# A change to a kernel

A Trainium2 kernel in raw Bass. Each change is traced through the code before it is run; then its result is given, and at the end why.

## The inputs

From the reference program:

~~~python
D_MODEL = 1024
BATCH = 1
SEQ = 256
DEPTH = 2
DEC_BATCH = 8
DEC_SEQ = 1
PAST_LEN = 256
PAGE_SIZE = 128
N_HEADS = 8
N_KV_HEADS = 2
HEAD_DIM = 64
GROUP = N_HEADS // N_KV_HEADS
Q_W = N_HEADS * HEAD_DIM
KV_W = N_KV_HEADS * HEAD_DIM
CMP_BLOCK = 32
CMP_STRIDE = 16
CMP_HIDDEN = 128
SEL_BLOCK = 64
N_SEL = 8
WINDOW = 512
Q_BLOCK = 128
ROPE_THETA = 10000.0
SSM_WIDTH = D_MODEL // 2
SSM_GROUP = 16
SSM_GROUPS = SSM_WIDTH // SSM_GROUP
SSM_STATE = 64
SSM_CHUNK = 128
D_FF = 11 * D_MODEL // 4
CONV_W = 3
PLE_DIM = 256
EPS = 1e-6
NEG_INF = -1e30
FORCE_SCORE = 1e9
SCALE = HEAD_DIM ** -0.5
SPLIT_SIZES = (Q_W, KV_W, KV_W, KV_W, KV_W, KV_W, KV_W, 3 * N_HEADS, SSM_WIDTH, D_MODEL, D_MODEL)
N_IN = sum(SPLIT_SIZES)
kernel_name = 'nsa_s5_hybrid_decode_step'
~~~

The reference program's inputs, by name, type and shape:

~~~text
x_prompt: float32 [1, 256, 1024]
x_sample: float32 [8, 1, 1024]
cache_cmp: float32 [2, 20, 128, 2, 2, 64]
cache_sel: float32 [2, 20, 128, 2, 2, 64]
cache_win: float32 [2, 8, 256, 2, 2, 64]
state_ssm_re: float32 [2, 8, 32, 64]
state_ssm_im: float32 [2, 8, 32, 64]
state_conv: float32 [2, 8, 2, 2816]
page_table: int32 [8, 2]
p_prompt: float32 [2, 1, 256, 256]
p_sample: float32 [2, 8, 1, 256]
g_attn: float32 [2, 1024]
w_in: float32 [2, 1024, 3864]
g_q: float32 [2, 64]
g_kc: float32 [2, 64]
g_ks: float32 [2, 64]
g_kw: float32 [2, 64]
cmp_wk1: float32 [2, 32, 64, 128]
cmp_pek: float32 [2, 32, 64]
cmp_wk2: float32 [2, 128, 64]
cmp_wv1: float32 [2, 32, 64, 128]
cmp_pev: float32 [2, 32, 64]
cmp_wv2: float32 [2, 128, 64]
ssm_a_re: float32 [2, 32, 64]
ssm_a_im: float32 [2, 32, 64]
ssm_log_dt: float32 [2, 32]
ssm_b_re: float32 [2, 32, 64, 16]
ssm_b_im: float32 [2, 32, 64, 16]
ssm_c_re: float32 [2, 32, 16, 64]
ssm_c_im: float32 [2, 32, 16, 64]
ssm_d: float32 [2, 32, 16]
w_a: float32 [2, 512, 1024]
w_glu1: float32 [2, 512, 1024]
w_glu2: float32 [2, 512, 1024]
w_o: float32 [2, 1024, 1024]
g_ffn: float32 [2, 1024]
w_up: float32 [2, 1024, 5632]
conv_w: float32 [2, 3, 2816]
conv_b: float32 [2, 2816]
w_down: float32 [2, 2816, 1024]
g_ple: float32 [2, 1024]
w_ple_gate: float32 [2, 1024, 1024]
w_ple: float32 [2, 256, 1024]
~~~

## The kernel

This version passes the check below. Parts that the changes do not touch are left out, as marked.

~~~python
from contextlib import ExitStack
import concourse.bass as bass
from concourse import mybir
F32 = mybir.dt.float32
I32 = mybir.dt.int32
ALU = mybir.AluOpType
ACT = mybir.ActivationFunctionType
AX = mybir.AxisListType.X
ds = bass.ds
P = 128
D, DEPTH, SEQ, NB = 1024, 2, 256, 8
NT = SEQ + NB
KD = D // P
H, KV, HD = 8, 2, 64
# ... lines 15 to 18 left out
SSMW, GC, NG, NS_ = 512, 16, 32, 64
ST = NG * NS_ // P
# ... lines 21 to 23 left out
FF = 2816
KF = FF // P
PLE = 256
# ... lines 27 to 40 left out
SLOTS = 5
# ... lines 42 to 44 left out
B_AT = (2, None)
SUM_AT = (0, 0)
# ... lines 47 to 53 stand in the diff
GATES_IN_HEADS = (1, 5, 9, 13)
ROOT_AT = (15, 15)
SQUARES_AT = ((13, 13), (12, 13))
PLAIN_UP = 2
PAIRS = KD // 2
HT = NT // 2
ACT_PRO, DVE_PRO = 4, 6
BANKS, ACT_BANKS = 3, 4
# ... lines 62 to 67 left out
def act_stages(L):
    own, coming = L == 0, L + 1 < DEPTH
    return offsets((
        ("qkv", 3 * len(QW_CHUNKS) + 2 * NB + 4 + 4 * own + 2 * len(GATES_AT[L])), ("pe", 1), ("states", 1),
        ("gates_rotary", 2), ("turn_qk", 8), ("cmp", 1), ("gate_cmp", 1), ("hidden", 2),
        ("v_cmp", 3), ("gate_softmax", 1), ("s_probs", 2), ("gate_out", 1), ("p_cmp", 1), ("s_out", 1), ("p_probs", 2 * H + len(GATES_IN_HEADS)), ("glu", KD), ("conv", 1),
        ("ple_in", 2), ("up", PLAIN_UP), ("gate_rows", 1), ("next_b", 4 * coming), ("ple", KD), ("ple_gate", KD)))
def dve_stages(L):
# ... lines 76 to 83 stand in the diff
V_BASE = [DVE_PRO + sum(V_SIZE[:L]) for L in range(DEPTH + 1)]
def act_jobs(L, stage, n=0):
    return A_BASE[L] + A_AT[L][stage] + n
# ... lines 87 to 97 stand in the diff
def caches_turned(L, s):
    j = 2 * s + 1 + LAG[L]
    return act_jobs(L, "qkv", qkv_jobs(L, j - 1) + (j < JOBS) + 1)
# ... lines 101 to 107 stand in the diff
    names = []
# ... lines 109 to 126 left out
V_LOADS = 16 * (NB * PAGES + 2)
# ... lines 128 to 133 stand in the diff
    ctx = ExitStack()
    with ctx:
        def sb(name, shape, dt=F32):
            return ctx.enter_context(nc.sbuf_tensor(name, shape, dt))
        def sem(name):
            return ctx.enter_context(nc.semaphore(name))
        ring = sb("ring", [P, SLOTS, SLOT])
        hT = sb("hT", [P, KD, NT])
# ... lines 142 to 146 left out
        sg = sb("sg", [P, 2, KD, NT])
# ... lines 148 to 218 left out
        zf = z[:].rearrange("p t n -> p (t n)")
# ... lines 220 to 223 left out
        down_out = uTf[:, HT:HT + 2 * NT].rearrange("p (r t) -> p r t", r=2)
# ... lines 225 to 230 stand in the diff
        sgf = sg[:].rearrange("p g k t -> p (g k t)")
        XS = sgf[:, 0:4 * PAIRS * HT].rearrange("p (j k t) -> p j k t", j=4, k=PAIRS)
# ... lines 233 to 239 left out
        pT = kall[:, FF + 3 * PLE:FF + 3 * PLE + 2 * NT].rearrange("p (k t) -> p k t", k=2)
# ... lines 241 to 270 left out
        cvT = PTf[:, 4 * NT + 10 * KF:4 * NT + 30 * KF].rearrange("p (t f) -> p t f", f=KF)
        ident = c_id[:]
        bankA = [ctx.enter_context(nc.psum_tensor(f"bank_act{i}", [P, 512], F32)) for i in range(ACT_BANKS)]
        banksV = ctx.enter_context(nc.psum_tensor("bank_dve", [P, BANKS, 512], F32))
        bankV = [banksV[:, i, :] for i in range(BANKS)]
# ... lines 276 to 279 left out
        weights_in = [sem(f"weights_in{i}") for i in range(SLOTS)]
        weights_used = sem("weights_used")
        act_ready, act_freed = sem("act_ready"), sem("act_freed")
        dve_ready, dve_freed = sem("dve_ready"), sem("dve_freed")
# ... lines 284 to 292 left out
        rows_out, cmp_out = sem("rows_out"), sem("cmp_out")
# ... lines 294 to 296 left out
        states_out, conv_out, y_out = sem("states_out"), sem("conv_out"), sem("y_out")
# ... lines 298 to 318 left out
        merged = sem("merged")
        h_done = sem("h_done")
        gate_copied, conved, ff_gelu = sem("gate_copied"), sem("conved"), sem("ff_gelu")
        gate_summed, tapped, gated_done = sem("gate_summed"), sem("tapped"), sem("gated_done")
        first_copied, halves_ready, old_ready = sem("first_copied"), sem("halves_ready"), sem("old_ready")
# ... lines 324 to 329 stand in the diff
        def blocks(m, nk):
            w = ring[:, m % SLOTS, 0:nk * 256].rearrange("p (k j n) -> p j k n", k=nk, j=2)
# ... lines 332 to 337 stand in the diff
            n = DOWN_PARTS[c % 3][1] // 2
            flat = vpf[:, 0:4 * P * n] if c == 0 else (zf, sgf)[c % 2][:, 0:4 * P * n]
# ... lines 340 to 343 left out
        def x_quarter(x, j, n):
            return x[:, j - 1:KD:2, HT * (n - 1):HT * n]
# ... lines 346 to 349 left out
        def _(sp):
# ... lines 351 to 379 left out
            for L in range(DEPTH):
                for m, (name, i) in enumerate(CHUNKS[L]):
# ... lines 382 to 429 left out
                    elif name == "down":
                        k0, nk = DOWN_PARTS[i % 3]
# ... lines 432 to 450 left out
        def slot_count(m):
            return sum(16 * dmas_of(n) for n, _ in sum(CHUNKS, [])[m % SLOTS:m + 1:SLOTS])
        @block.gpsimd
        def _(pool):
            def await_(what, count):
                pool.wait_ge(what, count)
            with nc.allow_non_contiguous_dma(reason="short rows"):
                def load(dst, src, done):
                    pool.dma_start(dst, src).then_inc(done, 16)
                def parameters(L):
                    load(bst[:, 0], A["ssm_b_re"].rearrange("l (i g) s c -> (g s) (l i) c", g=2)[:, ds(L * ST, ST), :], smat_in)
                    load(bst[:, 1], A["ssm_b_im"].rearrange("l (i g) s c -> (g s) (l i) c", g=2)[:, ds(L * ST, ST), :], smat_in)
                    load(cst_c[:, 0], A["ssm_c_re"].rearrange("l (k g) c s -> (g c) (l k) s", g=8)[:, ds(L * 4, 4), :], smat_in)
                    load(cst_c[:, 1], A["ssm_c_im"].rearrange("l (k g) c s -> (g c) (l k) s", g=8)[:, ds(L * 4, 4), :], smat_in)
                    for j, g in enumerate(("g_q", "g_kc", "g_ks", "g_kw")):
                        load(gains[:, j, :], A[g][ds(L, 1), :].broadcast_to([P, HD]), more_in)
                    load(w2[:, 0, :], A["cmp_wk2"].rearrange("l f d -> (l f) d")[ds(L * P, P), :], more_in)
                    load(w2[:, 1, 0:32], A["cmp_wk2"].rearrange("l f d -> (l f) d")[ds(L * P, P), 32:64], more_in)
                    load(w2[:, 1, 32:64], A["cmp_wk2"].rearrange("l f d -> (l f) d")[ds(L * P, P), 0:32], more_in)
                    load(w2[:, 2, :], A["cmp_wv2"].rearrange("l f d -> (l f) d")[ds(L * P, P), :], more_in)
                    load(pe_rows[:, 0, :], A["cmp_pek"].rearrange("l (j a) d -> (l j) (a d)", a=2)[ds(L * 16, 16), :], pe_in)
                    load(pe_rows[:, 1, :], A["cmp_pev"].rearrange("l (j a) d -> (l j) (a d)", a=2)[ds(L * 16, 16), :], pe_in)
                    load(h0_rows[:, 0, :], A["state_ssm_re"].rearrange("l s (i g) n -> (l s i) (g n)", g=2)[ds(L * P, P), :], h0_in)
                    load(h0_rows[:, 1, :], A["state_ssm_im"].rearrange("l s (i g) n -> (l s i) (g n)", g=2)[ds(L * P, P), :], h0_in)
# ... lines 475 to 478 left out
                for L in range(DEPTH):
                    def link(ins):
                        step[0] += 1
                        ins.then_inc(pool_step, 1)
                        pool.wait_ge(pool_step, step[0])
# ... lines 484 to 557 left out
                    pool.dma_start(win_s.rearrange("l s t v g d -> (l s) (t v g d)")[ds(L * NB, NB), (PAST - 1) * 256:PAST * 256],
                                   z[0:NB, 2, 1024:1280]).then_inc(rows_out, 16)
                    await_(o_ready, L * 5 + 1)
                    states = A["state_conv"].rearrange("l s j (f x) -> (l s j f) x", x=P)
                    load(conv_rows[:, 0:3, :], states[ds(L * 16 * KF, 15 * KF), :].rearrange("(k r) x -> r k x", k=3), conv_in)
                    load(conv_rows[0:KF, 3, :], states[ds((L * 16 + 15) * KF, KF), :], conv_in)
                    load(conv_rows[KF:4 * KF, 3, :], A["conv_w"].rearrange("l j (f x) -> (l j f) x", x=P)[ds(L * 3 * KF, 3 * KF), :], conv_in)
# ... lines 565 to 598 stand in the diff
                        b21, b22 = act[:, 2 * p + 1, 0:HT], act[:, 2 * p + 1, HT:NT]
                        t = act_sums(p)
                        link(pool.tensor_tensor(t[:, 0], b12, b11, ALU.subtract))
# ... lines 602 to 611 stand in the diff
                await_(rows_out, DEPTH * 80)
                await_(cmp_out, DEPTH * 16)
                await_(states_out, DEPTH * 64)
                await_(conv_out, DEPTH * 144)
                pool.wait_ge(y_out, 64)
        @block.tensor
        def _(pe):
            def run(L, program, base_a, base_v):
                n_a, n_v, chunk = [0], [0], [0]
                def act_bank():
                    n = n_a[0]
                    n_a[0] += 1
                    if n >= ACT_BANKS or base_a is not None:
                        count = (base_a if base_a is not None else 0) + (n - ACT_BANKS + 1 if n >= ACT_BANKS else 0)
                        pe.wait_ge(act_freed, count)
                    return bankA[n % ACT_BANKS]
                def dve_bank():
                    n = n_v[0]
                    n_v[0] += 1
                    if n >= BANKS or base_v is not None:
                        count = (base_v if base_v is not None else 0) + (n - BANKS + 1 if n >= BANKS else 0)
                        pe.wait_ge(dve_freed, count)
                    return bankV[n % BANKS]
                def next_chunk():
                    m = L * NCH + chunk[0]
                    chunk[0] += 1
                    pe.wait_ge(weights_in[m % SLOTS], slot_count(m))
                    fresh[0] = True
                    return ring[:, m % SLOTS, :]
                fresh = [False]
                def mm(out, lhsT, rhs, k, nk):
                    ins = pe.matmul(out, lhsT, rhs, start=(k == 0), stop=(k == nk - 1))
                    if fresh[0]:
                        assert k < nk - 1
                        ins.then_inc(weights_used, 1)
                        fresh[0] = False
                    return ins
# ... lines 649 to 674 left out
            def direct(L, dve_bank):
                pe.wait_ge(dve_freed, c_taken(L))
                bank = dve_bank()
                for q in range(NQ):
                    for r in range(2):
                        for j in range(2):
                            i = 2 * q + j
                            last = pe.matmul(bank[64 * j:64 * j + 32, 32 * q:32 * q + 32], bpads[L][:, r, i, 1].rearrange("p g c -> p (g c)"),
                                             CT[:, r, i // 4, 32 * (i % 4):32 * (i % 4) + 32], start=(r == 0), stop=(r == 1))
                last.then_inc(dve_ready, 1)
                pe.wait_ge(h0_in, L * 32 + 32)
                bank = dve_bank()
                for j in range(2):
                    last = pe.transpose(bank[:, P * j:P * j + P], h0_rows[:, j, :], ident)
                last.then_inc(dve_ready, 1)
# ... lines 690 to 704 left out
            def layer(L, act_bank, dve_bank, next_chunk, mm):
# ... lines 706 to 733 left out
                def columns(width, tiles, rhs, nk, claim, ready, norm=None):
                    w = next_chunk()[:, 0:nk * width].rearrange("p (k n) -> p k n", k=nk)
                    for j in range(tiles):
                        bank = claim()
                        for k in range(nk):
                            if norm is not None and j == 0:
                                normed_to(norm, k)
                            last = mm(bank[:, 0:NT], w[:, k, P * j:P * j + P], rhs[:, k, :], k, nk)
                        last.then_inc(ready, 1)
# ... lines 743 to 1032 left out
                last.then_inc(act_ready, 1)
                pe.wait_ge(ple_in, L * 32 + 32)
                for k in range(2):
                    bank = act_bank()
                    for t in range(2):
# ... lines 1038 to 1044 stand in the diff
                    for half, claim, ready in ((0, act_bank, act_ready), (1, dve_bank, dve_ready)):
                        bank = claim()
                        for k in range(KD):
# ... lines 1048 to 1050 left out
                                normed_to(1, k)
                            last = mm(bank[:, 0:NT], w[:, k, P * half:P * half + P], hgT[k] if f == 0 else xn[:, k, :], k, KD)
# ... lines 1053 to 1062 stand in the diff
                    done = L * (KF - PLAIN_UP) + f - PLAIN_UP + 1
                    bank = dve_bank()
                    product(bank[:, 0:HT], w[1, 1], x_quarter(xn, 1, 1))
# ... lines 1066 to 1068 left out
                    pe.wait_ge(w_second_ready, done)
# ... lines 1070 to 1095 left out
                for i in range(KD // 2):
                    banks = []
                    for j in range(3):
# ... lines 1099 to 1102 left out
                        k0, n = DOWN_PARTS[j][0] // 2, DOWN_PARTS[j][1] // 2
                        final = j == 2
                        done = L * DOWN_CHUNKS + c + 1
# ... lines 1106 to 1109 left out
                        pe.wait_ge(v_second_ready, done)
                        last = part(banks[0][:, 2 * HT:3 * HT], k0, n, lambda k: s[:, 1, k], t2, False, final)
                        if final:
                            last.then_inc(dve_ready, 1)
                        if j == 0:
                            banks.append(dve_bank())
                        pe.wait_ge(v_sum_ready, done)
                        part(banks[1][:, 0:HT], k0, n, lambda k: s[:, 0, k], t1, True, final)
                        pe.wait_ge(v_diff_ready, done)
                        last = part(banks[1][:, HT:2 * HT], k0, n, lambda k: s[:, 2, k], t3, False, final)
                        if final:
                            last.then_inc(dve_ready, 1)
                        if j == 0:
                            banks.append(dve_bank())
                        pe.wait_ge(v_fourth_ready, done)
                        part(banks[2][:, 0:HT], k0, n, lambda k: s[:, 3, k], b22, True, final)
                        last = part(banks[2][:, HT:2 * HT], k0, n, lambda k: w[2, 2][:, k], t4, False, final)
                        if final:
                            last.then_inc(dve_ready, 1)
                        if c == 1:
                            pe.wait_ge(tapped, L * KF + KF)
                            pe.wait_ge(gate_summed, L * SUMMED + SUMMED)
                            bank = act_bank()
                            for k in range(2):
# ... lines 1134 to 1146 stand in the diff
                    bank = act_bank()
# ... lines 1148 to 1156 stand in the diff
                        pe.wait_ge(h_done, L * KD + KD + 4)
                        for t in range(3):
# ... lines 1159 to 1162 left out
                            last.then_inc(dve_ready, 1)
# ... lines 1164 to 1183 left out
        def _(act_):
            n = [0]
            def fn(out, in_, func=ACT.Copy, **kw):
                return act_.activation(out, in_, func, **kw)
            def take(base):
                act_.wait_ge(act_ready, base + (n[0] + 1))
                n[0] += 1
                return bankA[(n[0] - 1) % ACT_BANKS]
            act_.sem_inc(o_taken, 1)
            act_.sem_inc(y_taken, 2)
            def squares(L, i, done, at, tiles=range(KD)):
                for k in tiles:
                    act_.wait_ge(done, at(k))
                    fn((sq0 if i == 0 else xn)[:, k, :], hT[:, k, :], ACT.Square).then_inc(squared, 1)
# ... lines 1198 to 1200 left out
            def angles(L):
                act_.wait_ge(trig_arg, L + 1)
                fn(sm[:, 3, :], sm[:, 2, :], ACT.Exp)
                fn(cs[:, 0], ang[:, 2], ACT.Sin, scale=-1.0, bias=c_bias[:, 1:2])
                fn(cs[:, 1], ang[:, 0], ACT.Sin).then_inc(trig_ready, 1)
# ... lines 1206 to 1237 left out
            for L in range(DEPTH):
# ... lines 1239 to 1431 left out
                for o in range(KD):
                    if o >= 2:
                        act_.wait_ge(merged, L * KD + o - 1)
                    fn(tg[:, o % 2, :], take(base)[:, 0:NT], ACT.Tanh, scale=0.5).then_inc(act_freed, 1)
                fn(cvT.rearrange("p t f -> p (t f)"), take(base)[:, 0:20 * KF]).then_inc(act_freed, 1)
                for k in range(2):
                    fn(pT[:, k, :], take(base)[:, 0:NT]).then_inc(act_freed, 1)
                if L + 1 < DEPTH:
# ... lines 1440 to 1446 stand in the diff
                        act_.wait_ge(gated_done, L * KF + f - 1)
                    fn(tg[:, f % 2, :], cv[:, f % 2, :], ACT.Gelu_apprx_tanh).then_inc(ff_gelu, 1)
                def newest_tap(f):
                    fn(cv[:, f % 2, :], GV[:, f % 2, 0, 2:2 + NT], ACT.Identity, scale=cvT[:, 18, f:f + 1], bias=cvT[:, 19, f:f + 1]).then_inc(tapped, 1)
                act_.wait_ge(rows_out, L * 80 + 80)
                act_.wait_ge(cmp_out, L * 16 + 16)
# ... lines 1453 to 1472 left out
                for i in range(KD // 2):
                    act_.wait_ge(dve_ready, down_bank(L, i, 0))
                    fn(first_down, bankV[(down_bank(L, i, 0) - 1 - V_BASE[L]) % BANKS][:, 0:HT]).then_inc(first_copied, 1)
                    squares(L, 2, h_summed, lambda k: L * (KD // 2) + k // 2 + 1, (2 * i, 2 * i + 1))
# ... lines 1477 to 1489 stand in the diff
                        act_.wait_ge(h_done, L * KD + (KD + o - 1))
# ... lines 1491 to 1503 left out
        def _(dve):
            n, step = [0], [0]
            def take(base):
                dve.wait_ge(dve_ready, base + (n[0] + 1))
                n[0] += 1
                return bankV[(n[0] - 1) % BANKS]
            def link(ins):
                step[0] += 1
                ins.then_inc(dve_step, 1)
                dve.wait_ge(dve_step, step[0])
            tt, ts, stt = dve.tensor_tensor, dve.tensor_scalar, dve.scalar_tensor_tensor
            MUL, ADD, SUB, MAX, MIN = ALU.mult, ALU.add, ALU.subtract, ALU.max, ALU.min
            def add_squares(L, i, k):
                sq = sq0 if i == 0 else xn
                if k >= 1:
                    dve.wait_ge(squared, L * 3 * KD + (i * KD + k + 1))
                    ins = tt(sq[:, k, :], sq[:, k - 1, :], sq[:, k, :], ADD)
                    if k < KD - 1:
                        link(ins)
                    else:
                        ins.then_inc(added, 1)
            def gained(L, i, k):
                ts(hgT[k], hT[:, k, :], prm2[:, L, KD * i + k:KD * i + k + 1], None, MUL).then_inc(hg_ready, 1)
            dt, th, ma, mag, abr, abi, den, am1, zr, zi, t1, t2, mag2 = (sm[:, j, :] for j in range(13))
# ... lines 1528 to 1546 left out
            def prep_products(L):
# ... lines 1548 to 1559 left out
                tt(t1, abi, ai, MUL)
                link(tt(t2, am1, ai, MUL))
                tt(zr, zr, t1, ADD)
# ... lines 1563 to 1581 stand in the diff
                link(tt(bw[5], bw[0], abib, MUL))
                tt(bw[1], bw[1], bw[3], SUB)
# ... lines 1584 to 1603 left out
            def prep_direct(L, base):
# ... lines 1605 to 1643 left out
            for L in range(DEPTH):
# ... lines 1645 to 1647 left out
                def norm(i):
# ... lines 1649 to 1656 left out
                    for k in range(KD):
                        if i < 2:
                            tt(xn[:, k, :], hgT[k], rstd[:], MUL).then_inc(normed, 1)
                        else:
                            stt(xn[:, k, :], hT[:, k, :], prm[:, KD * i + k:KD * i + k + 1], rstd[:], MUL, MUL).then_inc(normed, 1)
# ... lines 1662 to 1668 stand in the diff
                for q in range(NQ):
                    dve.wait_ge(rot_ready, L * NQ + q + 1)
                    lo, hi = sorted((n[0] % BANKS, (n[0] + 1) % BANKS))
# ... lines 1672 to 1814 left out
                tt(SP_, SP_, csum[:].unsqueeze(2).broadcast_to([P, 16, NCMP]), MUL).then_inc(c_prob, 1)
# ... lines 1816 to 1818 left out
                    weigh(u)
# ... lines 1820 to 1825 stand in the diff
                    stt(cv[:, o % 2, :], tg[:, o % 2, :], 1.0, bank[:, 0:NT], ADD, MUL).then_inc(dve_freed, 1)
# ... lines 1827 to 1836 stand in the diff
                dve.wait_ge(act_freed, act_jobs(L, "conv", 1))
                dve.wait_ge(rows_out, L * 80 + 80)
                dve.wait_ge(cmp_out, L * 16 + 16)
# ... lines 1840 to 1845 left out
                def more_weight_sums(f):
                    m = L * NCH + UP_AT[L] + f
                    done = L * (KF - PLAIN_UP) + f - PLAIN_UP + 1
# ... lines 1849 to 1853 left out
                    dve.wait_ge(w_diff_ready, done)
                    tt(out[:, 1], w[2, 2], out[:, 2], SUB).then_inc(w_second_ready, 1)
                    dve.wait_ge(w_second_ready, done)
                    tt(out[:, 3], w[1, 2], out[:, 1], SUB).then_inc(w_fourth_ready, 1)
                def more_down_sums(c):
                    m = L * NCH + DOWN_AT[L] + c
# ... lines 1860 to 1865 stand in the diff
                    tt(out[:, 3], w[1, 2], out[:, 1], SUB).then_inc(v_fourth_ready, 1)
                def conv(f):
                    dve.wait_ge(tapped, L * KF + f + 1)
                    x, c = GV[:, f % 2, 0, :], cv[:, f % 2, :]
                    tap = [cvT[:, 16 + j, f:f + 1] for j in range(2)]
                    link(stt(c[:, 0:SEQ], x[:, 1:1 + SEQ], tap[1], c[:, 0:SEQ], MUL, ADD))
                    stt(c[:, 0:SEQ], x[:, 0:SEQ], tap[0], c[:, 0:SEQ], MUL, ADD)
                    tt(c[:, SEQ:NT], old_taps[:, :, f], c[:, SEQ:NT], ADD).then_inc(conved, 1)
# ... lines 1874 to 1889 left out
                dve.wait_ge(old_ready, L + 1)
# ... lines 1891 to 1894 left out
                for f in range(PLAIN_UP, KF):
# ... lines 1896 to 1902 stand in the diff
                    dve.wait_ge(dve_freed, base + n[0])
                    bank = take(base)
                    link(tt(second, both[:, 1:2, 2:2 + HT].broadcast_to([P, 2, HT]), bank[:, 0:2 * HT].rearrange("p (r t) -> p r t", r=2), ADD))
                    tt(both[:, 1, 2 + 2 * HT:2 + 3 * HT], both[:, 1, 2 + HT:2 + 2 * HT], bank[:, 0:HT], ADD).then_inc(dve_freed, 1)
# ... lines 1907 to 1914 left out
                    tt(second, second, bank[:, 0:2 * HT].rearrange("p (r t) -> p r t", r=2), ADD).then_inc(dve_freed, 1)
                    dve.wait_ge(dve_freed, base + n[0])
                    dve.sem_inc(gate_summed, 1)
                conv(KF - 1)
                gated(KF - 1)
                for c in range(DOWN_CHUNKS):
# ... lines 1921 to 1943 stand in the diff
                        second = both[:, :, HT:NT]
                        link(tt(second, both[:, 1:2, 0:HT].broadcast_to([P, 2, HT]), bank[:, 0:2 * HT].rearrange("p (r t) -> p r t", r=2), ADD))
                        tt(corner, both[:, 1, HT:NT], bank[:, 0:HT], ADD).then_inc(dve_freed, 1)
                        dve.wait_ge(dve_freed, base + n[0])
                        bank = take(base)
                        tt(second, second, bank[:, 0:2 * HT].rearrange("p (r t) -> p r t", r=2), ADD).then_inc(dve_freed, 1)
# ... lines 1950 to 1959 left out
                for o in range(KD):
                    dve.wait_ge(act_freed, act_jobs(L, "ple_gate", o + 1))
                    link(stt(cv[:, o % 2, :], tg[:, o % 2, :], 1.0, plT[:, o, :], ADD, MUL))
                    stt(hT[:, o, :], cv[:, o % 2, :], 0.5, hT[:, o, :], MUL, ADD).then_inc(h_done, 1)
                    if o == 5 and L + 1 == DEPTH:
# ... lines 1965 to 1970 stand in the diff
                        add_squares(L + 1, 0, o - 1)
# ... lines 1972 to 2033 left out
~~~

## The check

Each version is built for the chip and then run in the instruction-level simulator with its race detector on. The run must end, and the outputs must be finite and agree with the reference within bounds. A version can fail by a data race, a semaphore race, a deadlock, NaN or inf, wrong values, a read of memory that it has not written, or a refusal by the build. The simulator fills memory that was never written with NaN and refuses most reads of bytes that still belong to an earlier tile.

## Change 1, to the kernel above

~~~diff
--- before.py
+++ after.py
@@ -47,7 +47,9 @@
 LAG = (3, 1)
 STEPS_AT = ((3, 5, 6, 7, 8, 9, 10, 12), (3, 4, 5, 6, 7, 8, 9, 10))
 OUTPUTS_AT = ((6, 7, 8, 9, 10, 12, 13, 14), (5, 6, 7, 8, 9, 10, 11, 12))
-DOWN_PREP = (3, 6, 9)
+SHARED_FROM = 3
+OUT_PAIRS = 3
+FIRSTS = OUT_PAIRS + 20 + KD // 2
 DOWN_PARTS = ((0, 8), (8, 8), (16, 6))
 DOWN_CHUNKS = 12
 PAGES_AT = ({8: (2,), 9: (3,), 11: (4, 5), 12: (6, 7)}, {8: (2, 3), 9: (4,), 11: (5, 6), 12: (7,)})
@@ -76,8 +78,8 @@
     own, coming = L == 0, L + 1 < DEPTH
     return offsets((
         ("norm0", 1), ("c", 2 * own), ("k0", own), ("h0", own),
-        ("drive", ST), ("s_gates", 1), ("k_cmp", 1), ("s_scores", 2), ("c_scores", 2), ("p_scores", 2 * H), ("w_a", KD), ("glu", KD), ("w_o", KD),
-        ("norm1", 1), ("up", PLAIN_UP + 3 * (KF - PLAIN_UP)), ("down", 3 * KD // 2 + 5 * coming), ("norm2", 1), ("result", 3 * (not coming))))
+        ("drive", ST), ("s_gates", 1), ("k_cmp", 1), ("s_scores", 2), ("c_scores", 2), ("p_scores", 2 * H), ("w_a", KD), ("glu", KD), ("w_o", 3 * OUT_PAIRS + KD - 2 * OUT_PAIRS),
+        ("norm1", 1), ("up", PLAIN_UP + 3 * (KF - PLAIN_UP)), ("down", 3 * KD // 2 + 3 * coming), ("norm2", 1), ("direct", 2 * coming), ("result", 3 * (not coming))))
 A_AT, A_SIZE = zip(*(act_stages(L) for L in range(DEPTH)))
 V_AT, V_SIZE = zip(*(dve_stages(L) for L in range(DEPTH)))
 A_BASE = [ACT_PRO + sum(A_SIZE[:L]) for L in range(DEPTH + 1)]
@@ -87,11 +89,11 @@
 def dve_jobs(L, stage, n=0):
     return V_BASE[L] + V_AT[L][stage] + n
 def c_taken(L):
-    return dve_jobs(0, "c", 2) if L == 0 else dve_jobs(L - 1, "down", 2 * 3 + 3)
+    return dve_jobs(0, "c", 2) if L == 0 else dve_jobs(L - 1, "down", 3 * 3 + 3)
 def params_taken(L):
     return 6 if L == 0 else dve_jobs(L - 1, "down", 3 + 1)
 def direct_taken(L):
-    return dve_jobs(0, "k0", 1) if L == 0 else dve_jobs(L - 1, "down", 3 * 3 + 4)
+    return dve_jobs(0, "k0", 1) if L == 0 else dve_jobs(L - 1, "direct", 1)
 JOBS = 3 * len(QW_CHUNKS)
 def qkv_jobs(L, j):
     return min(j + 1, JOBS) + max(0, j + 1 - LAG[L]) + 4 * (j >= U_AT) + 4 * (L == 0 and j >= B_AT[0]) + sum(2 - (g == 14) for g in GATES_AT[L] if g <= j) + (14 in GATES_AT[L] and j >= 16)
@@ -101,7 +103,9 @@
 def up_bank(L, f, b):
     return dve_jobs(L, "up", PLAIN_UP + 3 * (f - PLAIN_UP) + b + 1)
 def down_bank(L, i, b):
-    return dve_jobs(L, "down", 3 * i + b + 1 + ((i > 0) + 2 * (i > 1) + 2 * (i > 2)) * (L + 1 < DEPTH))
+    return dve_jobs(L, "down", 3 * i + b + 1 + ((i > 0) + 2 * (i > 2)) * (L + 1 < DEPTH))
+def h_after_out(L, k):
+    return L * (KD - OUT_PAIRS) + (k // 2 + 1 if k < 2 * OUT_PAIRS else k - OUT_PAIRS + 1)
 def probs_turned(L, u):
     return act_jobs(L, "p_probs", u + 1 + sum(v <= u for v in GATES_IN_HEADS))
 def weight_chunks(L):
@@ -128,6 +132,7 @@
 CHUNKS = [weight_chunks(L) for L in range(DEPTH)]
 NCH = len(CHUNKS[0])
 UP_AT = [CHUNKS[L].index(("up", 0)) for L in range(DEPTH)]
+OUT_AT = [CHUNKS[L].index(("w_o", 0)) for L in range(DEPTH)]
 DOWN_AT = [CHUNKS[L].index(("down", 0)) for L in range(DEPTH)]
 SUMMED = 1 + KF - PLAIN_UP
 def trunk(nc, A, C, O):
@@ -225,6 +230,9 @@
         corner = uTf[:, HT + 2 * NT:2 * HT + 2 * NT]
         old_taps = zf[:, 1724:1724 + NB * KF].rearrange("p (s f) -> p s f", s=NB)
         old_taps1 = zf[:, 1900:1900 + NB * KF].rearrange("p (s f) -> p s f", s=NB)
+        MS = zf[:, 0:4 * PAIRS * HT].rearrange("p (j k t) -> p j k t", j=4, k=PAIRS)
+        first_out, out_out = zf[:, 2112:2112 + HT], zf[:, 2112 + HT:2112 + HT + 2 * NT].rearrange("p (r t) -> p r t", r=2)
+        out_corner = zf[:, 2112 + HT + 2 * NT:2112 + 2 * HT + 2 * NT]
         WS = vpf[:, 0:4096].rearrange("p (b j k n) -> p b j k n", b=2, j=4, k=PAIRS)
         conv_rows = kall[0:5 * KF, 0:4 * P].rearrange("p (k x) -> p k x", k=4)
         gp_rows = kall[0:5 * KF, 0:2 * P].rearrange("p (k x) -> p k x", k=2)
@@ -324,6 +332,9 @@
         x_diff_ready, x_sums_ready = sem("x_diff_ready"), sem("x_sums_ready")
         w_diff_ready, w_sum_ready = sem("w_diff_ready"), sem("w_sum_ready")
         w_second_ready, w_fourth_ready = sem("w_second_ready"), sem("w_fourth_ready")
+        h_added, m_sums_ready = sem("h_added"), sem("m_sums_ready")
+        o_diff_ready, o_sum_ready = sem("o_diff_ready"), sem("o_sum_ready")
+        o_second_ready, o_fourth_ready = sem("o_second_ready"), sem("o_fourth_ready")
         h_summed, act_sums_ready = sem("h_summed"), sem("act_sums_ready")
         v_diff_ready, v_sum_ready = sem("v_diff_ready"), sem("v_sum_ready")
         v_second_ready, v_fourth_ready = sem("v_second_ready"), sem("v_fourth_ready")
@@ -332,6 +343,8 @@
             return {(i + 1, j + 1): w[:, i, j:nk:2, :] for i in range(2) for j in range(2)}
         def up_weights(L, f):
             return blocks(L * NCH + UP_AT[L] + f, KD)
+        def out_weights(L, i):
+            return blocks(L * NCH + OUT_AT[L] + i, KD)
         def down_weights(L, c):
             return blocks(L * NCH + DOWN_AT[L] + c, DOWN_PARTS[c % 3][1])
         def down_sums(c):
@@ -565,34 +578,38 @@
                     load(conv_rows[4 * KF:5 * KF, 3, :], A["conv_b"].rearrange("l (f x) -> (l f) x", x=P)[ds(L * KF, KF), :], conv_in)
                     load(p_rows[:, 0:2, :], A["p_prompt"].rearrange("l b (t p) k -> p (l b t) k", p=P)[:, ds(L * 2, 2), :], ple_in)
                     load(p_rows[0:NB, 2, :], A["p_sample"].rearrange("l s a k -> (l s) (a k)")[ds(L * NB, NB), :], ple_in)
-                    if L + 1 < DEPTH:
-                        await_(merged, L * KD + KD)
-                        await_(states_out, L * 64 + 64)
-                        parameters(L + 1)
+                    for i in range(OUT_PAIRS):
+                        m = L * NCH + OUT_AT[L] + i
+                        pool.wait_ge(weights_in[m % SLOTS], slot_count(m))
+                        pool.wait_ge(weights_used, SLOTS + m)
+                        w, out = out_weights(L, i), WS[:, i % 2]
+                        pool.tensor_tensor(out[:, 2], w[1, 1], w[2, 1], ALU.subtract).then_inc(o_diff_ready, 1)
+                        pool.tensor_tensor(out[:, 0], w[2, 1], w[2, 2], ALU.add).then_inc(o_sum_ready, 1)
                     def down_weight_sums(c):
                         m = L * NCH + DOWN_AT[L] + c
                         pool.wait_ge(weights_in[m % SLOTS], slot_count(m))
                         pool.wait_ge(weights_used, SLOTS + m)
-                        if c == 2:
-                            pool.wait_ge(gated_done, L * KF + KF)
                         w, out = down_weights(L, c), down_sums(c)
                         pool.tensor_tensor(out[:, 2], w[1, 1], w[2, 1], ALU.subtract).then_inc(v_diff_ready, 1)
                         pool.tensor_tensor(out[:, 0], w[2, 1], w[2, 2], ALU.add).then_inc(v_sum_ready, 1)
                     await_(act_freed, act_jobs(L, "conv", 1))
                     await_(rows_out, L * 80 + 80)
                     await_(cmp_out, L * 16 + 16)
-                    tap = [cvT[:, 16 + j, :].unsqueeze(1).broadcast_to([P, NB, KF]) for j in range(2)]
-                    pool.tensor_tensor(old_taps, cvT[:, 0:16:2, :], tap[0], ALU.mult)
-                    link(pool.tensor_tensor(old_taps1, cvT[:, 1:16:2, :], tap[1], ALU.mult))
-                    pool.tensor_tensor(old_taps, old_taps, old_taps1, ALU.add).then_inc(old_ready, 1)
                     m = L * NCH + UP_AT[L] + PLAIN_UP
                     pool.wait_ge(weights_in[m % SLOTS], slot_count(m))
                     pool.wait_ge(weights_used, SLOTS + m - 1)
                     w, out = up_weights(L, PLAIN_UP), WS[:, PLAIN_UP % 2]
                     pool.tensor_tensor(out[:, 2], w[1, 1], w[2, 1], ALU.subtract).then_inc(w_diff_ready, 1)
                     pool.tensor_tensor(out[:, 0], w[2, 1], w[2, 2], ALU.add).then_inc(w_sum_ready, 1)
+                    tap = [cvT[:, 16 + j, :].unsqueeze(1).broadcast_to([P, NB, KF]) for j in range(2)]
+                    pool.tensor_tensor(old_taps, cvT[:, 0:16:2, :], tap[0], ALU.mult)
+                    link(pool.tensor_tensor(old_taps1, cvT[:, 1:16:2, :], tap[1], ALU.mult))
+                    pool.tensor_tensor(old_taps, old_taps, old_taps1, ALU.add).then_inc(old_ready, 1)
                     await_(normed, L * 3 * KD + 2 * KD)
                     pool.tensor_tensor(XS[:, 2], x_quarter(xn, 2, 2), x_quarter(xn, 1, 2), ALU.subtract).then_inc(x_diff_ready, 1)
+                    if L + 1 < DEPTH:
+                        await_(states_out, L * 64 + 64)
+                        parameters(L + 1)
                     for p in range(KF // 2):
                         pool.wait_ge(gated_done, L * KF + 2 * p + 2)
                         b11, b12 = act[:, 2 * p, 0:HT], act[:, 2 * p, HT:NT]
@@ -602,10 +619,9 @@
                         link(pool.tensor_tensor(t[:, 1], b22, t[:, 0], ALU.subtract))
                         pool.tensor_tensor(t[:, 2], b21, t[:, 1], ALU.subtract)
                         pool.tensor_tensor(b12, b22, b12, ALU.subtract).then_inc(act_sums_ready, 1)
-                        if p == KF // 2 - 2:
-                            down_weight_sums(0)
-                    for c in range(1, DOWN_CHUNKS):
-                        down_weight_sums(c)
+                    if L + 1 < DEPTH:
+                        for c in range(SHARED_FROM, DOWN_CHUNKS):
+                            down_weight_sums(c)
                     await_(conv_out, L * 144 + 144)
                     await_(states_out, L * 64 + 64)
                 pool.wait_ge(copies_out, DEPTH * 32)
@@ -1038,7 +1054,30 @@
                         pe.transpose(bank[:, P * t:P * t + P], p_rows[:, t, P * k:P * k + P], ident)
                     pe.transpose(bank[:, SEQ:NT], p_rows[0:NB, 2, P * k:P * k + P], ident[0:NB, 0:NB]).then_inc(act_ready, 1)
                 pe.wait_ge(merged, L * KD + KD)
-                for i in range(4):
+                def product(region, lhs, rhs):
+                    for k in range(PAIRS):
+                        last = mm(region, lhs[:, k, :], rhs[:, k, :], k, PAIRS)
+                    return last
+                for i in range(OUT_PAIRS):
+                    next_chunk()
+                    w, s = out_weights(L, i), WS[:, i % 2]
+                    done = L * OUT_PAIRS + i + 1
+                    bank = dve_bank()
+                    product(bank[:, 0:HT], w[1, 1], x_quarter(sg[:, 0], 1, 1))
+                    product(bank[:, HT:2 * HT], w[1, 2], x_quarter(sg[:, 0], 2, 1))
+                    pe.wait_ge(m_sums_ready, L * PAIRS + PAIRS)
+                    pe.wait_ge(o_second_ready, done)
+                    product(bank[:, 2 * HT:3 * HT], s[:, 1], MS[:, 1]).then_inc(dve_ready, 1)
+                    bank = dve_bank()
+                    pe.wait_ge(o_sum_ready, done)
+                    product(bank[:, 0:HT], s[:, 0], MS[:, 0])
+                    pe.wait_ge(o_diff_ready, done)
+                    product(bank[:, HT:2 * HT], s[:, 2], MS[:, 2]).then_inc(dve_ready, 1)
+                    bank = dve_bank()
+                    pe.wait_ge(o_fourth_ready, done)
+                    product(bank[:, 0:HT], s[:, 3], x_quarter(sg[:, 0], 2, 2))
+                    product(bank[:, HT:2 * HT], w[2, 2], MS[:, 3]).then_inc(dve_ready, 1)
+                for i in range(KD // 2 - OUT_PAIRS):
                     columns(256, 2, sg[:, 0], KD, dve_bank, dve_ready)
                 for f in range(PLAIN_UP):
                     w = next_chunk()[:, 0:KD * 256].rearrange("p (k n) -> p k n", k=KD)
@@ -1053,10 +1092,6 @@
                         last.then_inc(ready, 1)
                         if f == 0 and half == 0:
                             sum_squares(1)
-                def product(region, lhs, rhs):
-                    for k in range(PAIRS):
-                        last = mm(region, lhs[:, k, :], rhs[:, k, :], k, PAIRS)
-                    return last
                 for f in range(PLAIN_UP, KF):
                     next_chunk()
                     w, s = up_weights(L, f), WS[:, f % 2]
@@ -1134,13 +1169,11 @@
                                 last = pe.transpose(bank[0:5 * KF, P * k:P * k + P], gcol[:, 5 * k:5 * k + 5, :].rearrange("p t f -> p (t f)"), ident)
                             last.then_inc(act_ready, 1)
                     if L + 1 < DEPTH:
-                        if c + 1 == DOWN_PREP[0]:
+                        if i == 0:
                             params_turned(L + 1, dve_bank)
-                        if c + 1 == DOWN_PREP[1]:
+                        if i == 2:
                             c_turned(L + 1, dve_bank)
                             b_turned(L + 1, act_bank)
-                        if c + 1 == DOWN_PREP[2]:
-                            direct(L + 1, dve_bank)
                 w = next_chunk()[:, 0:2 * 512].rearrange("p (k n) -> p k n", k=2)
                 pe.wait_ge(act_freed, act_jobs(L, "ple_in", 2))
                 for j in range(4):
@@ -1148,9 +1181,16 @@
                     for k in range(2):
                         last = mm(bank[:, 0:NT], w[:, k, P * j:P * j + P], pT[:, k, :], k, 2)
                     last.then_inc(act_ready, 1)
-                    if j == 1:
+                w = next_chunk()[:, 0:2 * 512].rearrange("p (k n) -> p k n", k=2)
+                for j in range(4):
+                    bank = act_bank()
+                    for k in range(2):
+                        last = mm(bank[:, 0:NT], w[:, k, P * j:P * j + P], pT[:, k, :], k, 2)
+                    last.then_inc(act_ready, 1)
+                    if j == 0:
                         sum_squares(2)
-                columns(512, 4, pT, 2, act_bank, act_ready)
+                if L + 1 < DEPTH:
+                    direct(L + 1, dve_bank)
                 for i in range(4):
                     columns(256, 2, xn, KD, act_bank, act_ready, 2 if i == 0 else None)
                     if i == 2 and L + 1 == DEPTH:
@@ -1440,7 +1480,11 @@
                     act_.wait_ge(states_out, L * 64 + 64)
                     with nc.allow_non_contiguous_dma(reason="short rows"):
                         small_parameters(L + 1)
-                squares(L, 1, dve_freed, lambda k: dve_jobs(L, "w_o", k + 1))
+                for i in range(OUT_PAIRS):
+                    act_.wait_ge(dve_ready, dve_jobs(L, "w_o", 3 * i + 1))
+                    fn(first_out, bankV[(V_AT[L]["w_o"] + 3 * i) % BANKS][:, 0:HT]).then_inc(first_copied, 1)
+                    squares(L, 1, h_added, lambda k: h_after_out(L, k), (2 * i, 2 * i + 1))
+                squares(L, 1, h_added, lambda k: h_after_out(L, k), range(2 * OUT_PAIRS, KD))
                 def gelu(f):
                     act_.wait_ge(conved, L * KF + f + 1)
                     if f >= 2:
@@ -1477,13 +1521,12 @@
                     if L + 1 < DEPTH:
                         if i == 0:
                             steps(L + 1)
-                        if i == 1:
+                            angles(L + 1)
+                        if i == 2:
                             b_taken(lambda: take(base))
-                        if i == 0:
-                            angles(L + 1)
                 for o in range(KD):
                     fn(plT[:, o, :], take(base)[:, 0:NT]).then_inc(act_freed, 1)
-                    if o == 1:
+                    if o == 4:
                         std(L, 2)
                 for o in range(KD):
                     if o >= 2:
@@ -1563,19 +1606,22 @@
                 link(tt(zi, zi, t2, SUB))
                 tt(zr, zr, den, MUL)
                 link(tt(zi, zi, den, MUL))
-            def prep_inputs(L):
+            def prep_pads(L):
                 dve.wait_ge(smat_in, L * 64 + 64)
                 for r in range(2):
                     last = tt(cpad[:, r], cst_c[:, r].unsqueeze(2).broadcast_to([P, 4, 2, NS_]),
                               c_rmask[:].unsqueeze(1).unsqueeze(3).broadcast_to([P, 4, 2, NS_]), MUL)
                 last.then_inc(c_ready, 1)
-                zrb, zib, abrb, abib = (x.unsqueeze(2).broadcast_to([P, ST, GC]) for x in (zr, zi, abr, abi))
+            def prep_drive(L):
+                zrb, zib = (x.unsqueeze(2).broadcast_to([P, ST, GC]) for x in (zr, zi))
                 tt(bw[0], bst[:, 0], zrb, MUL)
                 tt(bw[1], bst[:, 1], zib, MUL)
                 tt(bw[2], bst[:, 1], zrb, MUL)
                 link(tt(bw[3], bst[:, 0], zib, MUL))
                 tt(bw[0], bw[0], bw[1], SUB)
                 link(tt(bw[2], bw[2], bw[3], ADD))
+            def prep_drive_before(L):
+                abrb, abib = (x.unsqueeze(2).broadcast_to([P, ST, GC]) for x in (abr, abi))
                 tt(bw[1], bw[0], abrb, MUL)
                 tt(bw[3], bw[2], abib, MUL)
                 tt(bw[4], bw[2], abrb, MUL)
@@ -1662,7 +1708,9 @@
                 norm(0)
                 if L == 0:
                     prep_products(0)
-                    prep_inputs(0)
+                    prep_pads(0)
+                    prep_drive(0)
+                    prep_drive_before(0)
                     prep_outputs(0, base)
                     prep_direct(0, base)
                 old_s = h0[:].rearrange("p c (s i) -> p i c s", s=NB)
@@ -1820,6 +1868,21 @@
                 for o in range(KD):
                     stt(sg[:, 0, o, :], sg[:, 0, o, :], 1.0, take(base)[:, 0:NT], ADD, MUL).then_inc(dve_freed, 1)
                 dve.wait_ge(dve_freed, base + n[0])
+                def merge_sums(p):
+                    even, odd = sg[:, 0, 2 * p, :], sg[:, 0, 2 * p + 1, :]
+                    tt(MS[:, 2, p], odd[:, HT:NT], even[:, HT:NT], SUB)
+                    link(tt(MS[:, 0, p], even[:, HT:NT], even[:, 0:HT], SUB))
+                    link(tt(MS[:, 1, p], odd[:, HT:NT], MS[:, 0, p], SUB))
+                    tt(MS[:, 3, p], odd[:, 0:HT], MS[:, 1, p], SUB).then_inc(m_sums_ready, 1)
+                def more_out_sums(i):
+                    m = L * NCH + OUT_AT[L] + i
+                    done = L * OUT_PAIRS + i + 1
+                    w, out = out_weights(L, i), WS[:, i % 2]
+                    dve.wait_ge(weights_in[m % SLOTS], slot_count(m))
+                    dve.wait_ge(o_diff_ready, done)
+                    tt(out[:, 1], w[2, 2], out[:, 2], SUB).then_inc(o_second_ready, 1)
+                    dve.wait_ge(o_second_ready, done)
+                    tt(out[:, 3], w[1, 2], out[:, 1], SUB).then_inc(o_fourth_ready, 1)
                 for o in range(KD):
                     bank = take(base)
                     dve.wait_ge(act_freed, act_jobs(L, "glu", o + 1))
@@ -1827,10 +1890,45 @@
                     dve.wait_ge(dve_freed, base + n[0])
                     link(stt(cv[:, o % 2, :], sg[:, 1, o, :], 1.0, cv[:, o % 2, :], ADD, MUL))
                     stt(sg[:, 0, o, :], cv[:, o % 2, :], 0.5, sg[:, 0, o, :], MUL, ADD).then_inc(merged, 1)
-                for o in range(KD):
+                    if o == 0:
+                        dve.wait_ge(rows_out, L * 80 + 80)
+                        dve.wait_ge(cmp_out, L * 16 + 16)
+                    if o % 2 == 1:
+                        dve.wait_ge(merged, L * KD + o + 1)
+                        merge_sums(o // 2)
+                    if o == 6:
+                        more_out_sums(0)
+                for i in range(OUT_PAIRS):
+                    if i + 1 < OUT_PAIRS:
+                        more_out_sums(i + 1)
+                    both, second = out_out, out_out[:, :, HT:NT]
+                    bank = take(base)
+                    dve.wait_ge(first_copied, L * FIRSTS + i + 1)
+                    tt(both[:, :, 0:HT], first_out.unsqueeze(1).broadcast_to([P, 2, HT]), bank[:, HT:3 * HT].rearrange("p (r t) -> p r t", r=2), ADD).then_inc(dve_freed, 1)
+                    dve.wait_ge(dve_freed, base + n[0])
+                    bank = take(base)
+                    link(tt(second, both[:, 1:2, 0:HT].broadcast_to([P, 2, HT]), bank[:, 0:2 * HT].rearrange("p (r t) -> p r t", r=2), ADD))
+                    tt(out_corner, both[:, 1, HT:NT], bank[:, 0:HT], ADD).then_inc(dve_freed, 1)
+                    dve.wait_ge(dve_freed, base + n[0])
+                    bank = take(base)
+                    tt(second, second, bank[:, 0:2 * HT].rearrange("p (r t) -> p r t", r=2), ADD).then_inc(dve_freed, 1)
+                    dve.wait_ge(dve_freed, base + n[0])
+                    stt(hT[:, 2 * i, :], both[:, 0, :], 0.5, hT[:, 2 * i, :], MUL, ADD)
+                    stt(hT[:, 2 * i + 1, 0:HT], both[:, 1, HT:NT], 0.5, hT[:, 2 * i + 1, 0:HT], MUL, ADD)
+                    stt(hT[:, 2 * i + 1, HT:NT], out_corner, 0.5, hT[:, 2 * i + 1, HT:NT], MUL, ADD).then_inc(h_added, 1)
+                    dve.wait_ge(h_added, h_after_out(L, 2 * i))
+                    gained(L, 1, 2 * i)
+                    gained(L, 1, 2 * i + 1)
+                    if i >= 1:
+                        add_squares(L, 1, 2 * i - 2)
+                        add_squares(L, 1, 2 * i - 1)
+                for o in range(2 * OUT_PAIRS, KD):
                     stt(hT[:, o, :], take(base)[:, 0:NT], 0.5, hT[:, o, :], MUL, ADD).then_inc(dve_freed, 1)
                     dve.wait_ge(dve_freed, base + n[0])
+                    dve.sem_inc(h_added, 1)
                     gained(L, 1, o)
+                    if o == 2 * OUT_PAIRS:
+                        add_squares(L, 1, o - 2)
                     add_squares(L, 1, o - 1)
                 add_squares(L, 1, KD - 1)
                 norm(1)
@@ -1860,6 +1958,12 @@
                     done = L * DOWN_CHUNKS + c + 1
                     w, out = down_weights(L, c), down_sums(c)
                     dve.wait_ge(weights_in[m % SLOTS], slot_count(m))
+                    dve.wait_ge(weights_used, SLOTS + m)
+                    if c == 2:
+                        dve.wait_ge(gated_done, L * KF + KF)
+                    if L + 1 == DEPTH or c < SHARED_FROM:
+                        tt(out[:, 2], w[1, 1], w[2, 1], SUB).then_inc(v_diff_ready, 1)
+                        tt(out[:, 0], w[2, 1], w[2, 2], ADD).then_inc(v_sum_ready, 1)
                     dve.wait_ge(v_diff_ready, done)
                     tt(out[:, 1], w[2, 2], out[:, 2], SUB).then_inc(v_second_ready, 1)
                     dve.wait_ge(v_second_ready, done)
@@ -1896,7 +2000,7 @@
                     both = GV[:, f % 2]
                     first, second = both[:, :, 2:2 + HT], both[:, :, 2 + HT:2 + 2 * HT]
                     bank = take(base)
-                    dve.wait_ge(first_copied, L * (KF - PLAIN_UP + KD // 2) + f - PLAIN_UP + 1)
+                    dve.wait_ge(first_copied, L * FIRSTS + OUT_PAIRS + f - PLAIN_UP + 1)
                     tt(first, first_product.unsqueeze(1).broadcast_to([P, 2, HT]), bank[:, HT:3 * HT].rearrange("p (r t) -> p r t", r=2), ADD).then_inc(dve_freed, 1)
                     if f > PLAIN_UP:
                         conv(f - 1)
@@ -1921,23 +2025,25 @@
                     if c + 1 < DOWN_CHUNKS:
                         more_down_sums(c + 1)
                     if L + 1 < DEPTH:
-                        if c + 1 == DOWN_PREP[0]:
+                        if c == 2:
                             prep_steps(L + 1)
-                        if c == DOWN_PREP[0]:
+                        if c == 3:
                             prep_params(L + 1, base)
                             prep_angles(L + 1)
-                        if c == DOWN_PREP[0] + 1:
+                        if c == 4:
                             prep_products(L + 1)
-                            prep_inputs(L + 1)
-                        if c == DOWN_PREP[1]:
+                            prep_pads(L + 1)
+                        if c == 6:
+                            prep_drive(L + 1)
+                        if c == 7:
+                            prep_drive_before(L + 1)
+                        if c == 9:
                             prep_outputs(L + 1, base)
-                        if c == DOWN_PREP[2]:
-                            prep_direct(L + 1, base)
                     if c % 3 == 2:
                         i = c // 3
                         both = down_out
                         bank = take(base)
-                        dve.wait_ge(first_copied, (L + 1) * (KF - PLAIN_UP) + L * (KD // 2) + i + 1)
+                        dve.wait_ge(first_copied, L * FIRSTS + OUT_PAIRS + KF - PLAIN_UP + i + 1)
                         tt(both[:, :, 0:HT], first_down.unsqueeze(1).broadcast_to([P, 2, HT]), bank[:, HT:3 * HT].rearrange("p (r t) -> p r t", r=2), ADD).then_inc(dve_freed, 1)
                         dve.wait_ge(dve_freed, base + n[0])
                         bank = take(base)
@@ -1965,6 +2071,8 @@
                         for t in range(3):
                             m = P if t < 2 else NB
                             dve.tensor_copy(xrows[0:m, t, 0:512], take(base)[0:m, :]).then_inc(dve_freed, 1)
+                    if L + 1 < DEPTH and o == 1:
+                        prep_direct(L + 1, base)
                     if L + 1 < DEPTH:
                         dve.wait_ge(h_done, L * KD + (KD + o + 1))
                         gained(L + 1, 0, o)
~~~

### Trace

1. Hunks in order.
 - Constants: `DOWN_PREP` goes; `SHARED_FROM = 3`, `OUT_PAIRS = 3` and `FIRSTS = 27` come.
 - Stage tables: dve "w_o" becomes 3*3+8-6 = 11 jobs, "down" loses 2, and "direct" gets 2 after "norm2". `c_taken`, `direct_taken`, `down_bank` and `h_after_out` follow.
 - `OUT_AT`; new views `MS`, `first_out`, `out_out`, `out_corner` in `zf`; six new semaphores; `out_weights`.
 - Pool: forms two block sums per w_o pair into `WS`; `old_taps` moves behind the first up sums; `parameters` moves later; down sums are left to Pool only for layer 0, c >= 3.
 - PE: w_o pairs 0 to 2 as seven products; prep turns move; `direct` goes after the PLE matmuls.
 - ACT: copies `first_out`, squares on `h_added`.
 - DVE: `merge_sums`, `more_out_sums`, pair assembly, split prep functions, and its own `v_diff_ready`/`v_sum_ready` increments.

2. Job counts. PE claims three banks for each of three pairs, then two for the last `columns`: 11. DVE takes 9 + 2. For down in layer 0 the order is three banks, one params, three, three, two for c, three: 15 = 12 + 3. `down_bank` for i=3 adds 1+2, so 9+3+1 = 13, the first job after twelve. `c_taken` is 12. `direct` follows the norm2 bank on PE, and DVE's `prep_direct` at o == 1 follows norm(2). The counts agree.

3. New `zf` views. HT = 132, so `MS` is 4*4*132 = 2112 floats, 0 to 2112. `first_out` is 2112 to 2244, `out_out` runs to 2772, `out_corner` to 2904. They do not meet each other. `old_taps` (1724 to 1900) and `old_taps1` (to 2076) lie inside `MS`. Can Pool write taps while PE reads `MS`? Pool now first does `pool.wait_ge(weights_used, SLOTS + m - 1)` with m the third up chunk. Step 4 fixes the offset of that count.

4. Offset of `weights_used`. Each chunk increments once, at its first matmul. Its initial value is in left-out lines. At o == 6 DVE runs `more_out_sums(0)`, which waits for `o_diff_ready`, for which Pool waits `SLOTS + m`. PE starts w_o only after `pe.wait_ge(merged, L * KD + KD)`, so this wait cannot require w_o chunk 0 to have started. It must mean that chunk m-1 has started: an initial value of SLOTS, which is also what the two-deep `WS` needs, since chunk m-1 started means chunk m-2 finished. The Trainium skill's TensorE page says matmuls start and complete in program order. So in step 3 Pool waits until up 0 has started, all w_o products are done, and the taps do not race.

5. `zf` from the front. Rows in `z` still leave by DMA; at o == 0 DVE waits `rows_out` and `cmp_out` before the first `merge_sums`. `MS[:, 3]` reads `MS[:, 1]` after a link, and `m_sums_ready` reaches 4 per layer before PE reads any `MS`. Closed on printed lines.

6. Pair assembly. For i = 0, PE fills bank 0; ACT waits `dve_ready` at job 1, copies, and increments `first_copied`; DVE waits for that before reading the bank, so ACT and DVE do not share the bank at once. For i = 1, ACT overwrites `first_out` after job 4, which PE claims only after the release of job 1, the very DVE instruction that read `first_out`. The last pair is alike. The base for up is `L * FIRSTS + 3`, for down `+ 3 + 20`: 27 per layer. The squares follow `h_added`: 1, 1, 2, 2, 3, 3, 4, 5, matching `h_after_out`. Closed.

7. Does the moved prep block? After i = 0 the params bank is freed by DVE at c == 3. More sums for chunk 4 need only chunk 3 begun, whose first bank reuses one freed at c == 2. For c, DVE frees at c == 9 after sums for 10, which need chunk 9 begun; its first bank reuses pair 2's last, freed at c == 8. No cycle there.

8. Down sums in layer 0. The two semaphores now have two producers. DVE, for c < 3: `tt(out[:, 2], ...).then_inc(v_diff_ready, 1)`. Pool, from c = 3: the same increment in `down_weight_sums`. The count waited for is `done = L * DOWN_CHUNKS + c + 1`. Is DVE's third increment ordered before Pool's first?
 Pool for c = 3 waits `weights_in` and `SLOTS + m`, that is, the first matmul of chunk 2. That matmul follows chunk 1's last products, which wait `v_fourth_ready` at 2. On DVE, `more_down_sums(1)` gives that increment and only afterwards does loop c = 1 call `more_down_sums(2)`. So PE is released before DVE's chunk 2 sums.

9. Does chunk 2's first matmul wait for anything later on DVE? It accumulates in the banks of j == 0, so no new bank is claimed. The wait `v_second_ready` at 3 is printed after the left-out lines that should hold the plain products `w[1, 1]` and `w[1, 2]`. Those products do not use sums. At c == 1 PE waits `tapped` and `gate_summed`, both earlier than the down loop on DVE. Pool's `act_sums_ready` depends on `gated_done`, also earlier. The slot of chunk 3 needs no chunk 2 sum. Lines 1099 to 1102 and 1106 to 1109 are left out; nothing printed supplies the missing order.

10. Consequence. With `v_diff_ready` at 2, Pool's chunk 3 increment can bring it to 3 before DVE's chunk 2 difference completes. DVE's `dve.wait_ge(v_diff_ready, done)` with done = 3 guards its own read of `out[:, 2]` and can be met by either. The Trainium skill's VectorE page says same-engine order does not make a read after write safe, so that wait carries weight. PE's `v_sum_ready` wait at 3 stands behind its `v_second_ready` wait at 3. By timing DVE probably comes first, as Pool must first see the later matmul, so values would probably be right. The order is still not stated by any semaphore. Before the change Pool alone raised both.

11. Other shared places. For c >= 4 Pool is alone, and in layer 1 DVE is alone; its first increment of `v_diff_ready` follows its own wait for 12. Buffers: c = 3 goes to `sgf`, whose chunk 1 readers finished when chunk 2 began; c = 0 goes to `vpf` after up 20 is done; c = 2 in `zf` waits `gated_done`. The `o_*` semaphores have one producer each.

12. Weighing. The arithmetic, bank counts and overlays traced hold. What stands is the handover from DVE to Pool between down chunks 2 and 3 of layer 0: DVE's wait for 3 on `v_diff_ready` can be met by different increments. The forecast is a semaphore race reported there; a pass remains possible if a left-out wait orders the two.

Verdict before the run: it fails with a semaphore race (chance of passing: 36 in 100).

### Result

The version failed with a semaphore race.

~~~text
SemaphoreRace: Pool (I-1658) increments semaphore 204:v_diff_ready from 3 to 4 and is not ordered after DVE (I-10807)'s wait for it >= 3, which can be met by DVE (I-10804) (incremented it to 3) and also by this update: on hardware the wait may pass after either.
~~~

## Trying a fix

Steps 8 to 10 found this handover: DVE I-10804 raises `v_diff_ready` to 3, DVE I-10807 waits for it, and Pool I-1658 raises it to 4 unordered. Pool is given waits for DVE's three increments on `v_diff_ready` and on `v_sum_ready` before its chunk 3.

~~~diff
--- before.py
+++ after.py
@@ -621,4 +621,6 @@
                         pool.tensor_tensor(b12, b22, b12, ALU.subtract).then_inc(act_sums_ready, 1)
                     if L + 1 < DEPTH:
+                        pool.wait_ge(v_diff_ready, L * DOWN_CHUNKS + SHARED_FROM)
+                        pool.wait_ge(v_sum_ready, L * DOWN_CHUNKS + SHARED_FROM)
                         for c in range(SHARED_FROM, DOWN_CHUNKS):
                             down_weight_sums(c)
~~~

Both counts are 3 in layer 0, so Pool's increments to 4 follow every increment that waits for 3 count. DVE's chunk 2 sums need no Pool chunk 3 sum, so the waits close no cycle. No buffer or bank count changes. The remaining risk is a fault later in the run, in the moved `direct` or the second layer, that this race hid; a pass is more likely. Chance of passing: 77 in 100.

The patched version passed the check.

The run confirms that the two Pool waits close the reported race and that no further fault shows in the check; the patched version was not run on a chip. It ran both waits together, so neither is proven alone. This cures the fault and keeps the split of the sums. Pool's chunk 3 sums can no longer overlap DVE's chunk 2 difference and sum. No other printed handover needs mending.

## Why change 1 failed

An increment that a wait for at least a count did not count is safe when ordered after the wait, or after the increments that the wait counted; it races when ordered after neither and the wait can also be met by it in place of one that the wait counted. The message states the first half, and the passing run bears out the second. Before the change Pool alone raised both semaphores, so its queue gave that order.

Harm on a chip is unclear (not run). An early pass would let DVE read `out[:, 2]` by queue order only. The Trainium skill's VectorE page calls that unsafe back to back, but measured that one intervening DVE op removed it, and the `out[:, 0]` sum stands between. PE's wait on `v_second_ready` precedes its wait on `v_sum_ready`, and DVE issues the op that raises `v_second_ready` after both of its chunk 2 block sums.

The trace in hindsight. Step 8 decided it, by asking whether DVE's third increment precedes Pool's first; step 10 gave the count. Recounted and holding: the 11 and 15 jobs of step 2, the views up to 2904 of step 3, the 27 copies per layer of step 6. Step 10 rested the wait's weight on the VectorE page without its remedy of one intervening op, which the `out[:, 0]` sum supplies. Step 4's offset was inferred, since the initial increments are left out, and step 9 leaned on left-out PE lines. The failing result settles that no hidden wait orders the pair. PE's wait for 3 on `v_sum_ready` is not named by the message; the patched version orders that semaphore too.

To carry over. When a change splits work that one engine counted on a semaphore between two engines, check at the handover that the new producer's first increment is ordered after every wait for the old producer's last count, or after the increments that those waits count.
